# A change to a kernel

A Trainium2 kernel in raw Bass. Each change is traced through the code before it is run; then its result is given, and at the end why.

## The inputs

From the reference program:

~~~python
D_MODEL = 1024
BATCH = 1
SEQ = 1024
DEPTH = 1
HEAD_DIM = 64
H_GROUP = D_MODEL // 128
W_GROUP = H_GROUP * HEAD_DIM
N_GROUPS = 3
D_MIX = N_GROUPS * W_GROUP
D_IN = N_GROUPS * 4 * W_GROUP + H_GROUP
CHUNK = 64
N_LEFT_CHUNKS = 8
BAND = (N_LEFT_CHUNKS + 1) * CHUNK
REL_CLIP = 128
Q_BLOCK = 128
EPS = 1e-6
kernel_name = "hymba_style_sb_chunk_fox_hybrid"
_drawn_inputs = setup_inputs
def setup_inputs(seed: int = 0) -> dict:
    key = jax.random.key(seed)
    ks = jax.random.split(key, 10)
    f32 = jnp.float32
    x = jax.random.normal(ks[0], (BATCH, SEQ, D_MODEL), f32)
    norm_g = 1.0 + 0.02 * jax.random.normal(ks[1], (DEPTH, D_MODEL), f32)
    w_in = jax.random.normal(ks[2], (DEPTH, D_MODEL, D_IN), f32) * D_MODEL ** -0.5
    b_forget = 3.0 + 0.5 * jax.random.normal(ks[3], (DEPTH, H_GROUP), f32)
    q_norm_ch = 1.0 + 0.02 * jax.random.normal(ks[4], (DEPTH, HEAD_DIM), f32)
    k_norm_ch = 1.0 + 0.02 * jax.random.normal(ks[5], (DEPTH, HEAD_DIM), f32)
    q_norm_fox = 1.0 + 0.02 * jax.random.normal(ks[6], (DEPTH, HEAD_DIM), f32)
    k_norm_fox = 1.0 + 0.02 * jax.random.normal(ks[7], (DEPTH, HEAD_DIM), f32)
    rel_bias = 0.5 * jax.random.normal(ks[8], (DEPTH, H_GROUP, 2 * REL_CLIP + 1), f32)
    w_out = jax.random.normal(ks[9], (DEPTH, D_MIX, D_MODEL), f32) * D_MIX ** -0.5
    return {"x": x, "norm_g": norm_g, "w_in": w_in, "b_forget": b_forget,
            "q_norm_ch": q_norm_ch, "k_norm_ch": k_norm_ch,
            "q_norm_fox": q_norm_fox, "k_norm_fox": k_norm_fox,
            "rel_bias": rel_bias, "w_out": w_out}
def setup_inputs(seed=0):
    import zlib
    import numpy as np
    out = dict(_drawn_inputs(seed))
    spreads = {}
    factors = {'norm_g': 6.671,
     'q_norm_ch': 8.0,
     'k_norm_ch': 8.0,
     'q_norm_fox': 8.0,
     'k_norm_fox': 8.0,
     'rel_bias': 3.834}
    for name, (base, spread) in spreads.items():
        noise = np.random.default_rng([zlib.crc32(name.encode()), seed]).standard_normal(out[name].shape)
        drawn = base * np.exp(spread * noise) if base else spread * noise
        out[name] = __import__('jax').numpy.asarray(drawn.astype(out[name].dtype))
    for name, factor in factors.items():
        out[name] = (out[name] * factor).astype(out[name].dtype)
    return out
~~~

## The kernel

This version passes the check below. Parts that the changes do not touch are left out, as marked.

~~~python
from contextlib import ExitStack
import numpy as np
import concourse.bass as bass
from concourse import mybir
F32 = mybir.dt.float32
F32R = mybir.dt.float32r
ALU = mybir.AluOpType
ACT = mybir.ActivationFunctionType
AX = mybir.AxisListType
P = 128
SEQ = 1024
DM = 1024
HD = 64
HG = 8
WG = HG * HD
NGROUP = 3
DMIX = NGROUP * WG
RELW = 257
CHUNK = 64
WIN = 5
EPS = 1e-6
BIG_NEG = -1e30
KT = DM // P
TT = SEQ // P
MT = DMIX // P
PAIRS = NGROUP * HG // 2
PPG = HG // 2
NB = PAIRS * 2 * TT
HALF = 512
RING = 3
REVW = P * WIN + P
def group(n):
    return n // (2 * TT * PPG)
def slot(n):
    return (n // TT) % 2
def window(n):
    b = n % TT
    return (max(0, b - WIN + 1), min(b + 1, WIN)) if group(n) == 1 else (0, b + 1)
def score_parts(n):
    k0, nb = window(n)
    w = nb * P
    if w <= HALF:
        return 0, [(0, k0 * P, max(w, 256))]
    off = 256 if w == 640 else 0
    return off, [(off, k0 * P, HALF - off), (HALF, k0 * P + HALF - off, w + off - HALF)]
def chunks(n):
    nb = window(n)[1]
    return [(c, min(4, nb - c)) for c in range(0, nb, 4)]
CHUNK0 = [0]
for _n in range(NB):
    CHUNK0.append(CHUNK0[-1] + len(chunks(_n)))
def plan():
    steps = [("square", 0), ("square", 1)]
    for t in range(TT):
        steps.append(("x", t))
        if t + 2 < TT:
            steps.append(("square", t + 2))
        if t < 4:
            steps += [("weights", 0, 2 * t), ("weights", 0, 2 * t + 1)]
        if t >= 4:
            steps += [("project", 0, t - 4, 0, KT), ("raw", 0, t - 4)]
    for t in range(4, TT):
        steps += [("project", 0, t, 0, KT), ("raw", 0, t)]
    steps += [("norm", 0, 0), ("norm", 0, 1), ("heads", 0, 0, 0), ("vgate", 0, 0, 0)]
    steps += [("weights", 1, k) for k in range(KT - 2)]
    steps.append(("forget", 0))
    for n in range(NB + 3):
        j, r = divmod(n, 2 * TT)
        parts = []
        if n < NB and j + 1 < PAIRS:
            at, end = UNIT0[r], UNIT0[r + 1]
            while at < end:
                t, k = divmod(at, KT)
                k1 = min(KT, k + end - at)
                if not parts and k1 - k == end - at:
                    k1 = (k + k1 + 1) // 2
                parts.append([("project", j + 1, t, k, k1)] + ([("raw", j + 1, t)] if k1 == KT else []))
                at += k1 - k
        if n < NB:
            steps.append(("scores", n))
        if parts:
            steps += parts[0]
        if 2 <= n < NB + 2:
            steps.append(("values", n - 2))
        if n >= 3:
            steps.append(("fold", n - 3))
        if 1 <= n < NB + 1:
            steps.append(("turn", n - 1))
        for p in parts[1:]:
            steps += p
        if n >= NB:
            continue
        if r == 0:
            if j:
                steps.append(("norm", j, 1))
            if j + 1 < PAIRS:
                steps += [("weights", j + 1, KT - 2), ("weights", j + 1, KT - 1)]
        if r == 1:
            steps += [("heads", j, 0, 1), ("vgate", j, 0, 1), ("vgate", j, 1, 0)]
        if r == 3:
            steps.append(("heads", j, 1, 0))
        if r == 4:
            steps.append(("vgate", j, 1, 1))
        if r == 5:
            steps.append(("heads", j, 1, 1))
        if j + 1 < PAIRS:
            if r in (9, 15) and j + 1 >= PPG:
                steps.append(("stats", j + 1, r // 15))
            if r == 10:
                steps.append(("norm", j + 1, 0))
            if r == 11:
                steps += [("heads", j + 1, 0, 0), ("vgate", j + 1, 0, 0)]
        if 13 <= r and j + 2 < PAIRS:
            steps += [("weights", j + 2, k) for k in (2 * (r - 13), 2 * (r - 13) + 1)]
        if r < MT and j + 1 == PAIRS:
            steps += [("wout", 0, r)]
    steps.append(("mixed", 0))
    for t in range(TT):
        if t + 1 < TT:
            steps.append(("mixed", t + 1))
        steps.append(("out", t))
    return steps
UNITS = [0, 6, 5, 5, 4, 4, 3, 3, 7, 6, 5, 5, 4, 4, 3, 0]
UNIT0 = [sum(UNITS[:r]) for r in range(2 * TT + 1)]
assert UNIT0[-1] == KT * TT
PLAN = plan()
def turns_of(step):
    if step[0] == "x":
        return 2
    if step[0] == "heads":
        return 1
    if step[0] == "turn":
        return len(chunks(step[1]))
    if step[0] == "fold":
        return 1
    if step[0] == "mixed":
        return MT // 4
    return 0
TURN0, HI0 = {}, {}
_t = _h = 0
for _s in PLAN:
    TURN0[_s], HI0[_s] = _t, _h
    _t += turns_of(_s)
    _h += turns_of(_s) if _s[0] != "fold" else 0
VGATE = {s[1:]: i for i, s in enumerate(s for s in PLAN if s[0] == "vgate")}
NORM = {s[1:]: i for i, s in enumerate(s for s in PLAN if s[0] == "norm")}
NORM_A = 2 * PPG
def wchunk(step):
    if step[0] == "weights":
        return step[1] * KT + step[2]
    return PAIRS * KT + 2 * step[2]
def build(nc, x, norm_g, w_in, b_forget, q_norm_ch, k_norm_ch, q_norm_fox, k_norm_fox, rel_bias, w_out, out):
    decay_d = nc.dram_tensor("decay_scratch", (HG, SEQ), F32).ap()
    rev_d = nc.dram_tensor("bias_scratch", (HG, REVW), F32).ap()
    skew_d = nc.dram_tensor("skew_scratch", (HG, P, REVW), F32).ap()
    mix_d = nc.dram_tensor("mixed_scratch", (SEQ, DMIX), F32).ap()
    with ExitStack() as ctx:
        def sb(name, shape, dt=F32):
            return ctx.enter_context(nc.sbuf_tensor(name, shape, dt))
        def sem(name):
            return ctx.enter_context(nc.semaphore(name))
# ... lines 162 to 168 left out
        raw = sb("raw", [P, TT, HALF])
# ... lines 170 to 173 left out
        zbuf = sb("zbuf", [P, 2, SEQ])
        rbuf = sb("rbuf", [P, 2, SEQ + 1])
        bias = sb("bias", [P, 2, SEQ])
        pt = sb("pt", [P, RING, 4, 2, P], F32R)
        mo = sb("mo", [P, 2, TT, HD])
        ident = sb("ident", [P, P])
# ... lines 180 to 191 left out
        psS = ctx.enter_context(nc.psum_tensor("psS", [P, 2, 2 * HALF], F32))
        psT = ctx.enter_context(nc.psum_tensor("psT", [P, 2, HALF], F32))
        psO = ctx.enter_context(nc.psum_tensor("psO", [P, HALF], F32))
        psP = ctx.enter_context(nc.psum_tensor("psP", [P, HALF], F32))
# ... lines 196 to 208 left out
        s_turn = sem("s_turn")
        s_hi = sem("s_hi")
        s_evac = sem("s_evac")
        s_proj = sem("s_proj")
        s_wk = sem("s_wk")
        s_raw = sem("s_raw")
        s_sq = sem("s_sq")
# ... lines 216 to 230 left out
        s_pv = sem("s_pv")
# ... lines 232 to 257 left out
        xt = [raw[:, 2 * i:2 * i + 2, :].rearrange("p a b -> p (a b)") for i in range(4)]
        def by_head(w):
            return w.rearrange("p (h f c) -> p f h c", h=2, f=4)
        def part(f, s, u):
            return raw[:, 4 * u:4 * u + 4, (4 * s + f) * HD:(4 * s + f + 1) * HD]
        def nslot(n):
            a = 2 * TT * PPG
            return min(n, a), max(0, n - a)
        def last_turn(step):
            return TURN0[step] + turns_of(step)
        def bias_loads(n):
            return n // (2 * TT) - PPG + 1
        block = ctx.enter_context(nc.Block())
        @block.sync
        def _(sp):
            def load_mixed(t):
                if t % 4 == 0:
                    sp.wait_ge(s_mo[t // 2], 16 * PAIRS)
                    sp.wait_ge(s_mo[t // 2 + 1], 16 * PAIRS)
                if t >= 2:
                    sp.wait_ge(s_turn, last_turn(("mixed", t - 2)))
                sp.dma_start(mixin[:, (t % 2) * DMIX:(t % 2 + 1) * DMIX],
                             mix_d[t * P:(t + 1) * P, :]).then_inc(s_mx[t % 2], 16)
                if t < 2:
                    sp.wait_ge(s_turn, last_turn(("turn", NB - 2 + t)))
                else:
                    sp.wait_ge(s_res, t - 1)
                sp.dma_start(zbuf[:, t % 2, :], x[0, t * P:(t + 1) * P, :]).then_inc(s_xr[t % 2], 16)
            def load_weights(c):
                if c < PAIRS * KT:
                    j, k = divmod(c, KT)
                    g, jj = divmod(j, PPG)
                    src = w_in[0, k * P:(k + 1) * P, g * 4 * WG:(g + 1) * 4 * WG].rearrange(
                        "p (f c) -> p f c", f=4)[:, :, jj * P:(jj + 1) * P]
# ... lines 292 to 314 left out
            for step in PLAN:
                if step[0] == "x" and step[1] + 4 < TT:
                    t = step[1] + 4
                    sp.wait_ge(s_turn, 2 * (t - 3))
                    sp.dma_start(xt[t % 4], x[0, t * P:(t + 1) * P, :]).then_inc(s_x[t % 4], 16)
                if step == ("x", 4):
# ... lines 321 to 408 left out
        def _(act):
# ... lines 410 to 412 left out
            for step in PLAN:
# ... lines 414 to 423 left out
                if kind == "x":
                    t = step[1]
                    for u in range(2):
                        m = TURN0[step] + u
                        act.wait_ge(s_turn, m + 1)
                        nc.scalar.activation(hT[0][:, 4 * u:4 * u + 4, t * P:(t + 1) * P],
                                             psT[:, m % 2, :].rearrange("p (k q) -> p k q", k=4),
                                             ACT.Copy).then_inc(s_hi, 1)
                if kind == "forget":
                    act.wait_ge(s_wf, 16)
                    nc.scalar.activation(wf_hl[0], wf_raw, ACT.Copy).then_inc(s_fa, 1)
                    act.wait_ge(s_fd, 3)
                    nc.scalar.activation(f_rows[2], f_rows[1], ACT.Abs).then_inc(s_fa, 1)
# ... lines 437 to 440 left out
                if kind in ("weights", "wout"):
                    for i in range(1 if kind == "weights" else 2):
                        c = wchunk(step) + i
                        if kind == "weights":
                            dst = by_head(wpair[0][:, step[2], :])
                            src = wraw[:, c % 3, :].rearrange("p (f h c) -> p f h c", f=4, h=2)
                            if step[1]:
                                act.wait_ge(s_wk, KT * (step[1] - 1) + step[2] + 1)
                        else:
                            dst = wo[0][:, step[2], i * HALF:(i + 1) * HALF]
                            src = wraw[:, c % 3, :]
                            if step[2] == 0:
                                act.wait_ge(s_wk, KT * PAIRS)
                        act.wait_ge(s_wld[c % 3], 16 * (c // 3 + 1))
                        nc.scalar.activation(dst, src, ACT.Copy).then_inc(s_whi, 1)
                if kind == "raw":
                    _, j, t = step
# ... lines 458 to 460 left out
                    else:
                        act.wait_ge(s_wk, KT * (j + 1))
                    if t % 4 == 0 and j:
                        act.wait_ge(s_vlo, VGATE[j - 1, 1, t // 4] + 1)
# ... lines 465 to 467 left out
                            act.wait_ge(s_qc, norms)
                        else:
                            act.wait_ge(s_qn, norms - NORM_A)
                    if j == 0:
                        act.wait_ge(s_turn, 2 * (t // 2 + 5))
                    nc.scalar.activation(raw[:, t, :], psP[:, :], ACT.Copy).then_inc(s_raw, 1)
                if kind == "stats":
                    _, j, u = step
                    act.wait_ge(s_turn, last_turn(("heads", j - 1, 1, u)))
                    nc.scalar.activation(qks[:, :, 4 * u:4 * u + 4, :, :].rearrange("p s t f c -> p t s (f c)"),
                                         raw[:, 4 * u:4 * u + 4, :].rearrange("p t (s c) -> p t s c", s=2)[:, :, :, 0:P],
                                         ACT.Square).then_inc(s_sq, 1)
                if kind == "heads":
                    _, j, s, u = step
                    g = j // PPG
                    m = TURN0[step]
                    cols = slice(u * HALF, (u + 1) * HALF)
                    last = (j - 1) * 2 * TT + (s + 1) * TT
                    if j:
                        act.wait_ge(s_scores, last)
                    else:
                        act.wait_ge(s_fd, 1)
                    act.wait_ge(s_turn, m + 1)
                    nc.scalar.activation(stack[0:HD, s, 0, cols], psT[0:HD, m % 2, :], ACT.Copy,
                                         scale=gain[0:HD, g:g + 1])
                    nc.scalar.activation(stack[0:HD, s, 1, cols], psT[HD:P, m % 2, :], ACT.Copy,
                                         scale=gain[HD:P, g:g + 1])
                    nc.scalar.activation(stack[HD:P, s, 2, cols], psT[HD:P, m % 2, :], ACT.Copy,
                                         scale=gain[HD:P, g:g + 1]).then_inc(s_hi, 1)
                if kind == "vgate":
                    _, j, s, u = step
                    last = (j - 1) * 2 * TT + (s + 1) * TT
                    if j:
                        act.wait_ge(s_pv, CHUNK0[last])
                    nc.scalar.activation(vst[:, s, 4 * u:4 * u + 4, 0:HD], part(2, s, u), ACT.Copy).then_inc(s_vhi, 1)
                    if j:
                        act.wait_ge(s_evac, last_turn(("fold", last - TT + 4 * u + 3)))
                    nc.scalar.activation(gate[:, s, 4 * u:4 * u + 4, :], part(3, s, u), ACT.Tanh,
                                         scale=0.5).then_inc(s_ge, 1)
                if kind == "scores":
                    n = step[1]
                    off, _ = score_parts(n)
                    w = window(n)[1] * P
                    src = psS[:, n % 2, off:off + w]
                    q = n % 4
                    if group(n) == 0:
                        if n >= 2:
                            act.wait_ge(s_turn, last_turn(("turn", n - 2)))
                        else:
                            act.wait_ge(s_fd, 4)
                        act.wait_ge(s_scores, n + 1)
                        nc.scalar.activation(zbuf[:, n % 2, 0:w], src, ACT.Sigmoid)
                        nc.scalar.activation(rbuf[:, n % 2, 0:w], src, ACT.Sigmoid, scale=-1.0).then_inc(s_sig, 1)
                    else:
                        act.wait_ge(s_nm, nslot(n)[1] + 1)
                        if n >= 4 + 2 * TT * PPG:
                            act.wait_ge(s_rd, nslot(n)[1] - 3)
                        nc.scalar.activation(zbuf[:, n % 2, 0:w], zbuf[:, n % 2, 0:w], ACT.Exp,
                                             bias=small[:, q, 1:2], accum_out=small[:, q, 2:3]).then_inc(s_exp, 1)
                if kind == "values":
                    n = step[1]
                    act.wait_ge(s_pv, CHUNK0[n + 1])
                    nc.scalar.activation(ocopy[:, :], psO[:, 0:P], ACT.Copy).then_inc(s_oc, 1)
                if kind == "turn":
                    n = step[1]
                    for u, (c, nb) in enumerate(chunks(n)):
                        m = TURN0[step] + u
                        ci = CHUNK0[n] + u
                        if ci >= RING:
                            act.wait_ge(s_pv, ci - RING + 1)
                        act.wait_ge(s_turn, m + 1)
                        nc.scalar.activation(pt[:, ci % RING, 0:nb, 0, :],
                                             psT[:, m % 2, 0:nb * P].rearrange("p (b q) -> p b q", b=nb),
                                             ACT.Copy).then_inc(s_hi, 1)
                if kind == "mixed":
                    t = step[1]
                    if t == 0:
                        act.wait_ge(s_scores, NB)
                    if t >= 2:
                        act.wait_ge(s_oacc, t - 1)
                    for u in range(MT // 4):
                        m = TURN0[step] + u
                        act.wait_ge(s_turn, m + 1)
                        nc.scalar.activation(mixT[t % 2][0][:, u * HALF:(u + 1) * HALF], psT[:, m % 2, :],
                                             ACT.Copy).then_inc(s_hi, 1)
        @block.vector
        def _(dve):
# ... lines 555 to 563 left out
            for step in PLAN:
# ... lines 565 to 573 left out
                if kind == "x":
                    t = step[1]
                    for u in range(2):
                        m = TURN0[step] + u
                        dve.wait_ge(s_hi, HI0[step] + u + 1)
                        ks, q = slice(4 * u, 4 * u + 4), slice(t * P, (t + 1) * P)
                        nc.vector.tensor_tensor(hT[1][:, ks, q], psT[:, m % 2, :].rearrange("p (k q) -> p k q", k=4),
                                                hT[0][:, ks, q].bitcast(F32), ALU.subtract).then_inc(s_evac, 1)
                if kind == "forget":
                    dve.wait_ge(s_fa, 1)
                    nc.vector.tensor_tensor(wf_hl[1], wf_raw, wf_hl[0].bitcast(F32), ALU.subtract).then_inc(s_fd, 1)
                    dve.wait_ge(s_f, 1)
                    nc.vector.tensor_scalar(f_rows[1], psS[0:HG, 0, :], bf[:, 0:1], -1.0, ALU.add,
# ... lines 587 to 604 left out
                if kind == "stats":
# ... lines 606 to 609 left out
                    for s in range(2):
                        ins = nc.vector.tensor_reduce(half[:, 8 * s:8 * s + 8], qks[:, s, 4 * u:4 * u + 4, :, :].rearrange(
                            "p t f c -> p (t f) c"), AX.X, ALU.add)
                    ins.then_inc(s_sum, 1)
                    dve.wait_ge(s_sum, i + 1)
                    nc.vector.tensor_scalar(half, half, 1.0 / HD, EPS, ALU.mult, ALU.add).then_inc(s_ss, 1)
                if kind == "norm" and step[1] >= PPG:
                    _, j, u = step
                    dve.wait_ge(s_rs, TT + NORM[j, u] - NORM_A + 1)
                    for s in range(2):
                        r = rs[:, 16 * u + 8 * s:16 * u + 8 * s + 8].rearrange("p (t f) -> p t f", f=2)
                        for f in range(2):
                            ins = nc.vector.tensor_tensor(qks[:, s, 4 * u:4 * u + 4, f, :], part(f, s, u),
                                                          r[:, :, f:f + 1].broadcast_to([P, TT // 2, HD]), ALU.mult)
                    ins.then_inc(s_qn, 1)
                if kind == "heads":
                    _, j, s, u = step
                    g = j // PPG
                    m = TURN0[step]
                    cols = slice(u * HALF, (u + 1) * HALF)
                    dve.wait_ge(s_hi, HI0[step] + 1)
                    nc.vector.scalar_tensor_tensor(
                        out=stack[HD:P, s, 0, cols], in0=psT[0:HD, m % 2, :], scalar=gain[0:HD, g:g + 1],
# ... lines 633 to 636 left out
                    nc.vector.scalar_tensor_tensor(
                        out=stack[0:HD, s, 2, cols], in0=psT[HD:P, m % 2, :], scalar=gain[HD:P, g:g + 1],
                        in1=stack[HD:P, s, 2, cols].bitcast(F32), op0=ALU.mult, op1=ALU.subtract
                    ).then_inc(s_evac, 1)
                if kind == "vgate":
                    _, j, s, u = step
                    i = VGATE[j, s, u]
                    dve.wait_ge(s_vhi, i + 1)
                    nc.vector.tensor_tensor(vst[:, s, 4 * u:4 * u + 4, HD:P], part(2, s, u),
                                            vst[:, s, 4 * u:4 * u + 4, 0:HD].bitcast(F32), ALU.subtract).then_inc(s_vlo, 1)
                    gh = gate[:, s, 4 * u:4 * u + 4, :]
                    dve.wait_ge(s_ge, i + 1)
                    nc.vector.scalar_tensor_tensor(out=gh, in0=gh, scalar=1.0, in1=part(3, s, u), op0=ALU.add,
                                                   op1=ALU.mult).then_inc(s_gate, 1)
                if kind == "scores":
# ... lines 652 to 662 left out
                        dve.wait_ge(s_rem, 2 * n + 2)
                        nc.vector.tensor_tensor(zbuf[:, n % 2, 0:w], zbuf[:, n % 2, 0:w],
                                                rbuf[:, n % 2, 1:w + 1], ALU.mult).then_inc(s_w, 1)
                    else:
                        i = nslot(n)[1]
                        if n % TT == 0:
                            dve.wait_ge(s_bias[slot(n)], 16 * bias_loads(n))
                            if group(n) == 1:
                                dve.wait_ge(s_corner, 2 * (n // TT - 2 * PPG + 1))
                        dve.wait_ge(s_turn, last_turn(("turn", n - 2)))
                        dve.wait_ge(s_scores, n + 1)
                        if i >= 4:
                            dve.wait_ge(s_exp, i - 3)
                        add = bias[:, slot(n), 0:w] if group(n) == 2 else bias[:, slot(n), P * WIN - w:P * WIN]
                        nc.vector.tensor_tensor_reduce(out=zbuf[:, n % 2, 0:w], in0=psS[:, n % 2, off:off + w],
                                                       in1=add, scale=1.0, scalar=-3.0e38, op0=ALU.add, op1=ALU.max,
                                                       accum_out=small[:, q, 0:1]).then_inc(s_z, 1)
                        dve.wait_ge(s_z, i + 1)
                        nc.vector.tensor_scalar(small[:, q, 1:2], small[:, q, 0:1], -1.0, None,
                                                ALU.mult).then_inc(s_nm, 1)
                if kind == "values":
                    n = step[1]
                    if n >= 2:
                        dve.wait_ge(s_turn, last_turn(("fold", n - 2)))
                    dve.wait_ge(s_oc, n + 1)
                    nc.vector.tensor_tensor(osum[:, n % 2, :], psO[:, P:2 * P], ocopy[:, :], ALU.add).then_inc(s_os, 1)
                if kind == "turn":
                    n = step[1]
                    for u, (c, nb) in enumerate(chunks(n)):
                        m = TURN0[step] + u
                        ci = CHUNK0[n] + u
                        dve.wait_ge(s_hi, HI0[step] + u + 1)
                        nc.vector.tensor_tensor(pt[:, ci % RING, 0:nb, 1, :],
                                                psT[:, m % 2, 0:nb * P].rearrange("p (b q) -> p b q", b=nb),
                                                pt[:, ci % RING, 0:nb, 0, :].bitcast(F32),
                                                ALU.subtract).then_inc(s_evac, 1)
                if kind == "fold":
                    n = step[1]
                    b = n % TT
                    s = slot(n)
                    m = TURN0[step]
                    if b % 4 == 0:
                        if n >= 2 * TT:
                            dve.wait_ge(s_mo[2 * (b // 4) + s], 16 * (n // (2 * TT)))
                        dve.wait_ge(s_gate, VGATE[n // (2 * TT), s, b // 4] + 1)
                    if group(n):
# ... lines 709 to 711 left out
                        dve.wait_ge(s_rd, i + 1)
                    dve.wait_ge(s_turn, m + 1)
                    src = psT[:, m % 2, 0:HD]
                    if group(n):
                        nc.vector.scalar_tensor_tensor(out=mo[:, s, b, :], in0=src, scalar=small[:, n % 4, 3:4],
                                                       in1=gate[:, s, b, :], op0=ALU.mult,
                                                       op1=ALU.mult).then_inc(s_evac, 1)
                    else:
                        nc.vector.tensor_tensor(mo[:, s, b, :], src, gate[:, s, b, :], ALU.mult).then_inc(s_evac, 1)
                if kind == "mixed":
                    t = step[1]
                    for u in range(MT // 4):
                        m = TURN0[step] + u
                        dve.wait_ge(s_hi, HI0[step] + u + 1)
                        nc.vector.tensor_tensor(mixT[t % 2][1][:, u * HALF:(u + 1) * HALF], psT[:, m % 2, :],
                                                mixT[t % 2][0][:, u * HALF:(u + 1) * HALF].bitcast(F32),
                                                ALU.subtract).then_inc(s_evac, 1)
                if kind == "out":
                    t = step[1]
                    dve.wait_ge(s_oacc, t + 1)
                    dve.wait_ge(s_xr[t % 2], 16 * (t // 2 + 1))
                    if t < 2:
                        dve.wait_ge(s_w, 2 * TT * PPG)
                    else:
                        dve.wait_ge(s_out[t % 2], 16 * (t // 2))
# ... lines 737 to 739 left out
        def _(pe):
            pe.wait_ge(s_const, 11)
            for step in PLAN:
                kind = step[0]
                if kind == "x":
                    t = step[1]
                    pe.wait_ge(s_xn, t + 1)
                    for u in range(2):
                        m = TURN0[step] + u
                        if m >= 2:
                            pe.wait_ge(s_evac, m - 1)
                        for i in range(4):
                            ins = nc.tensor.transpose(psT[:, m % 2, i * P:(i + 1) * P],
                                                      xt[t % 4][:, (4 * u + i) * P:(4 * u + i + 1) * P], ident[:, :])
                        ins.then_inc(s_turn, 1)
                if kind == "forget":
                    pe.wait_ge(s_fd, 2)
                    pe.wait_ge(s_evac, 2 * TT)
                    for u in range(2):
# ... lines 759 to 764 left out
                if kind == "project":
# ... lines 766 to 771 left out
                    for k in range(k0, k1):
                        if t == 0:
                            pe.wait_ge(s_wlo, KT * j + k + 1)
                        for q, (a, b) in enumerate(((0, 0), (0, 1), (1, 0))):
                            ins = nc.tensor.matmul(psP[:, :], hT[a][:, k, t * P:(t + 1) * P], wpair[b][:, k, :],
                                                   start=(k == 0 and q == 0), stop=(k == KT - 1 and q == 2))
                        if t == TT - 1:
                            ins.then_inc(s_wk, 1)
                    if k1 == KT and t < TT - 1:
                        ins.then_inc(s_proj, 1)
                if kind == "heads":
                    _, j, s, u = step
                    m = TURN0[step]
                    if j < PPG:
                        pe.wait_ge(s_qc, NORM[j, u] + 1)
                    else:
                        pe.wait_ge(s_qn, NORM[j, u] - NORM_A + 1)
                    pe.wait_ge(s_evac, m - 1)
                    for i in range(4):
                        t = 4 * u + i
                        ins = nc.tensor.transpose(psT[:, m % 2, i * P:(i + 1) * P],
                                                  qks[:, s, t, :, :].rearrange("p f c -> p (f c)"), ident[:, :])
                    ins.then_inc(s_turn, 1)
                if kind == "scores":
                    n = step[1]
                    s, b = slot(n), n % TT
                    if b % 4 == 0:
                        pe.wait_ge(s_evac, last_turn(("heads", n // (2 * TT), s, b // 4)))
                    if n >= 2:
                        a, bc = nslot(n - 1)
                        if group(n - 2):
                            pe.wait_ge(s_z, bc)
                        else:
                            pe.wait_ge(s_sig, a)
                    elif n == 0:
                        pe.wait_ge(s_fd, 3)
                    qs = stack[:, s, 0, b * P:(b + 1) * P]
                    off, parts = score_parts(n)
                    for pi, (col, key, w) in enumerate(parts):
# ... lines 811 to 815 left out
                        if masked:
                            end = off + P * (b + 1) if b else 256
                            m0 = (1 if b else 1 + P) - (group(n) == 2)
                            ins = nc.tensor.matmul(psS[:, n % 2, end - 256:end], identr[:, :], mask[:, m0:m0 + 256],
                                                   start=False, stop=True)
                    ins.then_inc(s_scores, 1)
                if kind == "values":
                    n = step[1]
                    s = slot(n)
                    k0, total = window(n)
                    if n % 4 == 0:
                        pe.wait_ge(s_vlo, VGATE[n // (2 * TT), s, n % TT // 4] + 1)
                    if n:
                        pe.wait_ge(s_os, n)
                    for u, (c, nb) in enumerate(chunks(n)):
                        ci = CHUNK0[n] + u
                        pe.wait_ge(s_evac, TURN0[("turn", n)] + u + 1)
                        for i in range(nb):
                            ins = nc.tensor.matmul(psO[:, 0:2 * P], vst[:, s, k0 + c + i, :],
                                                   pt[:, ci % RING, i, :, :], start=(c + i == 0),
                                                   stop=(c + i == total - 1))
                        ins.then_inc(s_pv, 1)
                if kind == "turn":
                    n = step[1]
                    a, bc = nslot(n + 1)
                    if group(n):
                        pe.wait_ge(s_exp, bc)
                    else:
                        pe.wait_ge(s_w, a)
                    for u, (c, nb) in enumerate(chunks(n)):
                        m = TURN0[step] + u
                        pe.wait_ge(s_evac, m - 1)
                        for i in range(nb):
                            ins = nc.tensor.transpose(psT[:, m % 2, i * P:(i + 1) * P],
                                                      zbuf[:, n % 2, (c + i) * P:(c + i + 1) * P], ident[:, :])
                        ins.then_inc(s_turn, 1)
                if kind == "fold":
                    n = step[1]
                    m = TURN0[step]
                    pe.wait_ge(s_os, n + 1)
                    pe.wait_ge(s_evac, m - 1)
                    nc.tensor.matmul(psT[:, m % 2, 0:HD], osum[:, n % 2, :], foldm[:, :], start=True,
                                     stop=True).then_inc(s_turn, 1)
                if kind == "mixed":
                    t = step[1]
                    pe.wait_ge(s_mx[t % 2], 16 * (t // 2 + 1))
                    for u in range(MT // 4):
                        m = TURN0[step] + u
                        pe.wait_ge(s_evac, m - 1)
                        for i in range(4):
                            c = (t % 2) * DMIX + (4 * u + i) * P
                            ins = nc.tensor.transpose(psT[:, m % 2, i * P:(i + 1) * P], mixin[:, c:c + P], ident[:, :])
                        ins.then_inc(s_turn, 1)
                if kind == "out":
                    t = step[1]
                    pe.wait_ge(s_evac, last_turn(("mixed", t)))
                    if t == 0:
                        pe.wait_ge(s_wlo, PAIRS * KT + 2 * MT)
                        pe.wait_ge(s_z, NB - 2 * TT * PPG)
                    if t >= 2:
                        pe.wait_ge(s_res, t - 1)
                    for c in range(2):
                        for k in range(MT):
                            for q, (a, b) in enumerate(((0, 0), (0, 1), (1, 0))):
                                ins = nc.tensor.matmul(psS[:, t % 2, c * HALF:(c + 1) * HALF],
                                                       mixT[t % 2][a][:, k * P:(k + 1) * P],
                                                       wo[b][:, k, c * HALF:(c + 1) * HALF],
                                                       start=(k == 0 and q == 0), stop=(k == MT - 1 and q == 2))
                    ins.then_inc(s_oacc, 1)
_INS = ["x", "norm_g", "w_in", "b_forget", "q_norm_ch", "k_norm_ch", "q_norm_fox", "k_norm_fox", "rel_bias", "w_out"]
def kernel(**inputs):
# ... lines 887 to 892 left out
    for name in _INS:
        a = _np.ascontiguousarray(inputs[name])
        arrays[f"in_{name}_dram"] = a
        args.append(nc.dram_tensor(f"in_{name}_dram", a.shape, _mybir.dt.from_np(a.dtype), kind="ExternalInput").ap())
    args.append(nc.dram_tensor("out_0_dram", (1, SEQ, DM), _mybir.dt.float32, kind="ExternalOutput").ap())
# ... lines 898 to 901 left out
~~~

## The check

Each version is built for the chip and then run in the instruction-level simulator with its race detector on. The run must end, and the outputs must be finite and agree with the reference within bounds. A version can fail by a data race, a semaphore race, a deadlock, NaN or inf, wrong values, a read of memory that it has not written, or a refusal by the build. The simulator fills memory that was never written with NaN and refuses most reads of bytes that still belong to an earlier tile.

## Change 1, to the kernel above

~~~diff
--- before.py
+++ after.py
@@ -49,6 +49,33 @@
 CHUNK0 = [0]
 for _n in range(NB):
     CHUNK0.append(CHUNK0[-1] + len(chunks(_n)))
+def extras(j, r):
+    found = []
+    if r == 0:
+        if j:
+            found.append([("norm", j, 1)])
+        if j + 1 < PAIRS:
+            found.append([("weights", j + 1, KT - 2), ("weights", j + 1, KT - 1)])
+    if r == 1:
+        found += [[("heads", j, 0, 1)], [("vgate", j, 0, 1), ("vgate", j, 1, 0)]]
+    if r == 3:
+        found.append([("heads", j, 1, 0)])
+    if r == 4:
+        found.append([("vgate", j, 1, 1)])
+    if r == 5:
+        found.append([("heads", j, 1, 1)])
+    if j + 1 < PAIRS:
+        if r in (9, 15) and j + 1 >= PPG:
+            found.append([("stats", j + 1, r // 15)])
+        if r == 10:
+            found.append([("norm", j + 1, 0)])
+        if r == 11:
+            found += [[("heads", j + 1, 0, 0)], [("vgate", j + 1, 0, 0)]]
+    if 13 <= r and j + 2 < PAIRS:
+        found.append([("weights", j + 2, k) for k in (2 * (r - 13), 2 * (r - 13) + 1)])
+    if r < MT and j + 1 == PAIRS:
+        found.append([("wout", 0, r)])
+    return found
 def plan():
     steps = [("square", 0), ("square", 1)]
     for t in range(TT):
@@ -66,61 +93,34 @@
     steps.append(("forget", 0))
     for n in range(NB + 3):
         j, r = divmod(n, 2 * TT)
-        parts = []
-        if n < NB and j + 1 < PAIRS:
-            at, end = UNIT0[r], UNIT0[r + 1]
-            while at < end:
-                t, k = divmod(at, KT)
-                k1 = min(KT, k + end - at)
-                if not parts and k1 - k == end - at:
-                    k1 = (k + k1 + 1) // 2
-                parts.append([("project", j + 1, t, k, k1)] + ([("raw", j + 1, t)] if k1 == KT else []))
-                at += k1 - k
+        items = []
         if n < NB:
-            steps.append(("scores", n))
-        if parts:
-            steps += parts[0]
+            items.append([("scores", n)])
+        if n >= 3:
+            items.append([("fold", n - 3)])
         if 2 <= n < NB + 2:
-            steps.append(("values", n - 2))
-        if n >= 3:
-            steps.append(("fold", n - 3))
+            items.append([("values", n - 2)])
         if 1 <= n < NB + 1:
-            steps.append(("turn", n - 1))
-        for p in parts[1:]:
-            steps += p
-        if n >= NB:
-            continue
-        if r == 0:
-            if j:
-                steps.append(("norm", j, 1))
-            if j + 1 < PAIRS:
-                steps += [("weights", j + 1, KT - 2), ("weights", j + 1, KT - 1)]
-        if r == 1:
-            steps += [("heads", j, 0, 1), ("vgate", j, 0, 1), ("vgate", j, 1, 0)]
-        if r == 3:
-            steps.append(("heads", j, 1, 0))
-        if r == 4:
-            steps.append(("vgate", j, 1, 1))
-        if r == 5:
-            steps.append(("heads", j, 1, 1))
-        if j + 1 < PAIRS:
-            if r in (9, 15) and j + 1 >= PPG:
-                steps.append(("stats", j + 1, r // 15))
-            if r == 10:
-                steps.append(("norm", j + 1, 0))
-            if r == 11:
-                steps += [("heads", j + 1, 0, 0), ("vgate", j + 1, 0, 0)]
-        if 13 <= r and j + 2 < PAIRS:
-            steps += [("weights", j + 2, k) for k in (2 * (r - 13), 2 * (r - 13) + 1)]
-        if r < MT and j + 1 == PAIRS:
-            steps += [("wout", 0, r)]
+            items += [[("turn", n - 1, u)] for u in range(len(chunks(n - 1)))]
+        if n < NB:
+            items += extras(j, r)
+        at, units = (UNIT0[r], UNITS[r]) if n < NB and j + 1 < PAIRS else (0, 0)
+        done = 0
+        for i, item in enumerate(items):
+            steps += item
+            until = (i + 1) * units // len(items) if i + 1 < len(items) else units
+            while done < until:
+                t, k = divmod(at + done, KT)
+                k1 = min(KT, k + until - done)
+                steps += [("project", j + 1, t, k, k1)] + ([("raw", j + 1, t)] if k1 == KT else [])
+                done += k1 - k
     steps.append(("mixed", 0))
     for t in range(TT):
         if t + 1 < TT:
             steps.append(("mixed", t + 1))
         steps.append(("out", t))
     return steps
-UNITS = [0, 6, 5, 5, 4, 4, 3, 3, 7, 6, 5, 5, 4, 4, 3, 0]
+UNITS = [4, 4, 5, 5, 5, 4, 4, 3, 5, 5, 5, 4, 4, 4, 3, 0]
 UNIT0 = [sum(UNITS[:r]) for r in range(2 * TT + 1)]
 assert UNIT0[-1] == KT * TT
 PLAN = plan()
@@ -130,7 +130,7 @@
     if step[0] == "heads":
         return 1
     if step[0] == "turn":
-        return len(chunks(step[1]))
+        return 1
     if step[0] == "fold":
         return 1
     if step[0] == "mixed":
@@ -265,6 +265,8 @@
             return min(n, a), max(0, n - a)
         def last_turn(step):
             return TURN0[step] + turns_of(step)
+        def turned(n):
+            return last_turn(("turn", n, len(chunks(n)) - 1))
         def bias_loads(n):
             return n // (2 * TT) - PPG + 1
         block = ctx.enter_context(nc.Block())
@@ -279,7 +281,7 @@
                 sp.dma_start(mixin[:, (t % 2) * DMIX:(t % 2 + 1) * DMIX],
                              mix_d[t * P:(t + 1) * P, :]).then_inc(s_mx[t % 2], 16)
                 if t < 2:
-                    sp.wait_ge(s_turn, last_turn(("turn", NB - 2 + t)))
+                    sp.wait_ge(s_turn, turned(NB - 2 + t))
                 else:
                     sp.wait_ge(s_res, t - 1)
                 sp.dma_start(zbuf[:, t % 2, :], x[0, t * P:(t + 1) * P, :]).then_inc(s_xr[t % 2], 16)
@@ -512,7 +514,7 @@
                     q = n % 4
                     if group(n) == 0:
                         if n >= 2:
-                            act.wait_ge(s_turn, last_turn(("turn", n - 2)))
+                            act.wait_ge(s_turn, turned(n - 2))
                         else:
                             act.wait_ge(s_fd, 4)
                         act.wait_ge(s_scores, n + 1)
@@ -529,16 +531,16 @@
                     act.wait_ge(s_pv, CHUNK0[n + 1])
                     nc.scalar.activation(ocopy[:, :], psO[:, 0:P], ACT.Copy).then_inc(s_oc, 1)
                 if kind == "turn":
-                    n = step[1]
-                    for u, (c, nb) in enumerate(chunks(n)):
-                        m = TURN0[step] + u
-                        ci = CHUNK0[n] + u
-                        if ci >= RING:
-                            act.wait_ge(s_pv, ci - RING + 1)
-                        act.wait_ge(s_turn, m + 1)
-                        nc.scalar.activation(pt[:, ci % RING, 0:nb, 0, :],
-                                             psT[:, m % 2, 0:nb * P].rearrange("p (b q) -> p b q", b=nb),
-                                             ACT.Copy).then_inc(s_hi, 1)
+                    _, n, u = step
+                    nb = chunks(n)[u][1]
+                    m = TURN0[step]
+                    ci = CHUNK0[n] + u
+                    if ci >= RING:
+                        act.wait_ge(s_pv, ci - RING + 1)
+                    act.wait_ge(s_turn, m + 1)
+                    nc.scalar.activation(pt[:, ci % RING, 0:nb, 0, :],
+                                         psT[:, m % 2, 0:nb * P].rearrange("p (b q) -> p b q", b=nb),
+                                         ACT.Copy).then_inc(s_hi, 1)
                 if kind == "mixed":
                     t = step[1]
                     if t == 0:
@@ -669,7 +671,7 @@
                             dve.wait_ge(s_bias[slot(n)], 16 * bias_loads(n))
                             if group(n) == 1:
                                 dve.wait_ge(s_corner, 2 * (n // TT - 2 * PPG + 1))
-                        dve.wait_ge(s_turn, last_turn(("turn", n - 2)))
+                        dve.wait_ge(s_turn, turned(n - 2))
                         dve.wait_ge(s_scores, n + 1)
                         if i >= 4:
                             dve.wait_ge(s_exp, i - 3)
@@ -687,15 +689,15 @@
                     dve.wait_ge(s_oc, n + 1)
                     nc.vector.tensor_tensor(osum[:, n % 2, :], psO[:, P:2 * P], ocopy[:, :], ALU.add).then_inc(s_os, 1)
                 if kind == "turn":
-                    n = step[1]
-                    for u, (c, nb) in enumerate(chunks(n)):
-                        m = TURN0[step] + u
-                        ci = CHUNK0[n] + u
-                        dve.wait_ge(s_hi, HI0[step] + u + 1)
-                        nc.vector.tensor_tensor(pt[:, ci % RING, 0:nb, 1, :],
-                                                psT[:, m % 2, 0:nb * P].rearrange("p (b q) -> p b q", b=nb),
-                                                pt[:, ci % RING, 0:nb, 0, :].bitcast(F32),
-                                                ALU.subtract).then_inc(s_evac, 1)
+                    _, n, u = step
+                    nb = chunks(n)[u][1]
+                    m = TURN0[step]
+                    ci = CHUNK0[n] + u
+                    dve.wait_ge(s_hi, HI0[step] + 1)
+                    nc.vector.tensor_tensor(pt[:, ci % RING, 0:nb, 1, :],
+                                            psT[:, m % 2, 0:nb * P].rearrange("p (b q) -> p b q", b=nb),
+                                            pt[:, ci % RING, 0:nb, 0, :].bitcast(F32),
+                                            ALU.subtract).then_inc(s_evac, 1)
                 if kind == "fold":
                     n = step[1]
                     b = n % TT
@@ -829,26 +831,26 @@
                         pe.wait_ge(s_os, n)
                     for u, (c, nb) in enumerate(chunks(n)):
                         ci = CHUNK0[n] + u
-                        pe.wait_ge(s_evac, TURN0[("turn", n)] + u + 1)
+                        pe.wait_ge(s_evac, last_turn(("turn", n, u)))
                         for i in range(nb):
                             ins = nc.tensor.matmul(psO[:, 0:2 * P], vst[:, s, k0 + c + i, :],
                                                    pt[:, ci % RING, i, :, :], start=(c + i == 0),
                                                    stop=(c + i == total - 1))
                         ins.then_inc(s_pv, 1)
                 if kind == "turn":
-                    n = step[1]
+                    _, n, u = step
+                    c, nb = chunks(n)[u]
+                    m = TURN0[step]
                     a, bc = nslot(n + 1)
                     if group(n):
                         pe.wait_ge(s_exp, bc)
                     else:
                         pe.wait_ge(s_w, a)
-                    for u, (c, nb) in enumerate(chunks(n)):
-                        m = TURN0[step] + u
-                        pe.wait_ge(s_evac, m - 1)
-                        for i in range(nb):
-                            ins = nc.tensor.transpose(psT[:, m % 2, i * P:(i + 1) * P],
-                                                      zbuf[:, n % 2, (c + i) * P:(c + i + 1) * P], ident[:, :])
-                        ins.then_inc(s_turn, 1)
+                    pe.wait_ge(s_evac, m - 1)
+                    for i in range(nb):
+                        ins = nc.tensor.transpose(psT[:, m % 2, i * P:(i + 1) * P],
+                                                  zbuf[:, n % 2, (c + i) * P:(c + i + 1) * P], ident[:, :])
+                    ins.then_inc(s_turn, 1)
                 if kind == "fold":
                     n = step[1]
                     m = TURN0[step]
~~~

### Trace

1. The hunks in order.
 - `extras(j, r)`: new function returning the steps that the tail of `plan` appended. Steps only.
 - `plan`: each iteration builds `items`; `fold` now precedes `values`, `turn` becomes `("turn", n-1, u)`, and `project`/`raw` pieces follow items. Touches psT order, psP, `raw`, `wpair`.
 - `UNITS`: new split over r, with 4 units at r = 0.
 - `turns_of`: a turn step counts 1.
 - `turned(n)`: the last chunk's turn count. Used in `load_mixed`, ACT scores and DVE scores (`zbuf` reuse).
 - ACT, DVE and PE `turn`: one chunk each, touching `pt`, psT, `s_hi`, `s_evac`, `s_turn`.
 - PE `values`: waits on `last_turn(("turn", n, u))`.

2. Does the split keep the plan well formed? UNITS adds to 4+4+5+5+5+4+4+3 = 34, plus 5+5+5+4+4+4+3+0 = 30, so 64 = KT*TT and the assert holds. The running totals after each r are 4, 8, 13, 18, 23, 27, 31, 34, 39, 44, 49, 53, 57, 61, 64, 64. At r = 0, j = 0 the items are scores(0) and weights(1,6),(1,7): after item 0, `until` = 1*4//2 = 2, so `project 1,0,0..2`; after the last, 2..4. At n = NB to NB+2 `units` is 0 and `extras` is not called. The steps of `extras` match the removed ones in conditions and order. `k1 = min(KT, ...)` cuts pieces at t boundaries, and `raw` follows each k1 == 8.

3. Are turn numbers consistent across engines? TURN0 and HI0 are built from PLAN with 1 per turn step, and all engines walk PLAN. For a two-chunk n, `("turn",n,0)` gets m and `("turn",n,1)` gets m+1, contiguous or not. PE waits `s_evac, m - 1`, so turn m-2, the last user of bank m%2, is evacuated. ACT waits `s_turn, m + 1`; DVE waits `s_hi, HI0[step] + 1`, the count after this step's one copy, as HI0 skips only folds. The counts agree, and psT's two banks never have PE writing while ACT or DVE reads the same one.

4. Does `fold` before `values` make a cycle? Iteration n is scores(n), fold(n-3), values(n-2), turn(n-1,·). PE fold(n-3) waits `s_os, n - 2`, met by DVE values(n-3) in iteration n-1. DVE fold then waits PE's fold; DVE values(n-2) waits turn count of fold(n-4), iteration n-1. PE values(n-2) waits `s_os, n-2` and the evacuation of turn(n-2,u), also iteration n-1. `osum[:, n % 2]` is thus overwritten only after fold two earlier read it. At n = 3: fold(0) needs s_os 1 from values(0) at n = 2. At NB+2 only fold(NB-1) remains, needing values(NB-1) at NB+1. No backward edge appears.

5. Can the three-slot `pt` ring jam against the new order? ACT turn waits `s_pv, ci - RING + 1`. With two chunks per n', the second chunk ci needs chunk ci-3, which is chunk 0 of values(n'-1). In iteration n, n' = n-1, and values(n-2) precedes it on PE. The next fold waits for evacuation of turns already unblocked by that values step. One-chunk tiles need older chunks only where ring distance demands it, and those are earlier too. Closed by the `values` item standing before the `turn` items.

6. Is `zbuf` safe with a split turn? Both chunks of n wait on the full `s_exp`/`s_w` count from `nslot(n + 1)`. The next writer of slot n%2, scores n+2, waits `turned(n)`, the count after the last chunk: for nb = 5, chunk (4,1), u = 1. `load_mixed` uses `turned(NB-2+t)` likewise. A wait on only the first chunk would race, but the index is `len(chunks(n)) - 1`.

7. Earlier projection: does pair j+1 have its weights? At r = 0 units 0..3 need weights k 0..3 of j+1; k 0..5 were made at r = 13..15 of the previous pair (or in the prologue `range(KT - 2)` for pair 1). k 6, 7 are made at r = 0, and the units reaching k 4..7 are at r = 1. PE waits `s_wlo, KT * j + k + 1` in any case, so a late weight only stalls.
 Reuse: weights(j+2,0),(j+2,1) at r = 13 wait `s_wk` for units 56 and 57. At r = 13 items are scores, fold, values, two turns (nb = 5 for n-1) and weights; `until` runs 0,1,2,2,3, so 60 units are done before the weights item. At r = 14 k 2,3 need 60 units, and 61 stand before r = 14 begins. At r = 15 k 4,5 need 62, and 64 are done. ACT therefore waits only on PE work already earlier in the plan.

8. Is `raw` overwritten while pair j still reads it? raw(j+1,0) needs 8 units, reached at the end of r = 1. At r = 1 the last item is `[("vgate", j, 0, 1), ("vgate", j, 1, 0)]`; the item before gives at most `(len-1)*4//len` = 3 more units, 7 in total. So raw(j+1,0) follows vgate(j,1,0), and its ACT wait is `s_vlo, VGATE[j - 1, 1, t // 4] + 1`. Placed before that vgate it would have deadlocked ACT. raw(j+1,4) comes at unit 40, r = 9, after vgate(j,1,1) at r = 4. The DVE gate step also reads `part(3, s, u)` after its s_vlo increment; the lines between the printed waits of `raw` are left out, and this wait set is not changed by the diff, so nothing further is concluded there. Norm waits on s_qc/s_qn are printed, and norm(j,1) is at r = 0, earlier.

9. Are `raw` readers late enough? stats(j+1,0) is at r = 9 and norm(j+1,0) at r = 10; unit 32 falls in r = 7 (31 to 34). heads and vgate(j+1,0,0) are at r = 11. stats(j+1,1) is at r = 15; unit 64 falls at r = 14. All rows are written in time, and heads(j,1,0), heads(j,1,1) at r = 3 and 5 still precede the `qks` rewrite.

10. psP: a single accumulation at a time, cut between k pieces with `start` at k 0 and `stop` at k 7. Interposed matmuls and transposes go to psS, psO and psT. The Trainium skill's PSUM page says `first_mm` clears bits over the output's own 2 KiB bank; psP is a whole bank, so the open group keeps its bits. The project wait lines are left out (partly left out: kernel, load_weights) and their step form is unchanged.

11. vgate's waits: (j,1,0) at r = 1 wants `CHUNK0[16j]`, values(16j-1), which is an earlier item of that same iteration; (j,1,1) at r = 4 wants fold(16j-1), at r = 2. (j+1,0,0) at r = 11 wants fold(16j+3), r = 6. All precede. Fold's gate wait for n = 16j+8 (r = 11) uses vgate(j,1,0) from r = 1.

12. Weighing: no printed wait points forward in the plan on ACT, DVE or PE, all counters follow the same PLAN, and operands and engines are unaltered. The riskiest new access is raw(j+1,0) at r = 1 against vgate(j,1,0); the `until` rule that holds the last unit to the last item, with the s_vlo wait, closes it for `part(2, s, u)`. Residual risk is an unseen line keyed on the two-field turn step. The forecast is a pass.

Verdict before the run: it passes the check (chance of passing: 90 in 100).

### Result

The version failed with a data race.

~~~text
RaceCondition: Single-core race (core 0)
READ(raw) without proper synchronization with prior op WRITE(raw) which is Activation instruction #574, but this READ is only synchronized with Activation instructions through #573.
Prior Instruction I-1979 : ACT Activation wait:S[s_wk]>=48 out=[dt.float32@raw_set+3584:[[4096, 128], [1, 512]]] in=[dt.float32@psP_set:[[512, 128], [1, 512]], 0, 1, 0] func=ActivationFunctionType.Copy  update:S[s_raw]++1
Current Instruction I-1992 : ACT Activation wait:S[s_turn]>=205 out=[dt.float32@qks_set+512:[[2048, 128], [128, 4], [1024, 2], [1, 128]]] in=[dt.float32@raw_set+2048:[[4096, 128], [256, 8], [1, 128]], 0, 1, 0] func=ActivationFunctionType.Square  update:S[s_sq]++1
~~~

## Trying a fix

The write is ACT `raw(5,7)`: `s_wk` 48 = KT*6, offset 3584 = 7*HALF. The read is `stats(5,1)`, rows 4 to 7; its only wait, `s_turn` >= 205, orders the transposes of `heads(4,1,1)` and not this ACT copy. Formerly r = 15 had `values` before `fold`: `ocopy` followed `raw`, DVE `values` waited `s_oc`, DVE `fold` then raised `s_evac`, PE released the second turn chunk, and ACT waited for it. The change puts `fold` before `values`, so that return path is lost, and also places `raw` after the r = 14 weights, whose `s_whi` had covered it. `stats` needs completion of its four rows: `s_raw` >= TT*j + 4*u + 4, here 48. Waiting there keeps the new plan and also covers u = 0. For `vgate`, the preceding `heads` wait likely covers the rows.

~~~diff
--- before.py
+++ after.py
@@ -477,4 +477,5 @@
                     _, j, u = step
                     act.wait_ge(s_turn, last_turn(("heads", j - 1, 1, u)))
+                    act.wait_ge(s_raw, TT * j + 4 * u + 4)
                     nc.scalar.activation(qks[:, :, 4 * u:4 * u + 4, :, :].rearrange("p s t f c -> p t s (f c)"),
                                          raw[:, 4 * u:4 * u + 4, :].rearrange("p t (s c) -> p t s c", s=2)[:, :, :, 0:P],
~~~

Each `raw` step adds one to `s_raw`, in order of pair and row, so the new count is reached exactly when the last row read by `stats` has landed. Those copies stand earlier on ACT, so the wait cannot deadlock, and for u = 1 later increments follow it in program order. Main risks are an unseen second user of the count, or another ordering in the group 2 pairs that relied on `values` before `fold`; pairs up to j = 4 ran nearly through. Chance of passing: 84 in 100.

The patched version passed the check.

The run confirms that waiting for the 48th `raw` copy orders the rows that `stats` reads, and that no later order in the plan failed; the patched version was not run on a chip. It cures the fault. It gives up only ACT running `stats` ahead of the completion of those copies, and the new plan stays whole. The remark on `vgate`, and `s_whi` as cover for `raw`, rest on left-out lines. No other printed place needs mending.

## Why change 1 failed

The rule, as the message shows it for ACT: program order between two activations does not order a read after a write; ACT needs a wait on something that follows the write's completion, or an explicit drain. Before change 1 that order came by accident, through the `values`, `fold` and second `turn` chunk of the next iteration. On a chip (not run), four ACT activations stand between the pair. The Trainium skill's page "VectorE: DVE Perf Modes" has its stale reads on adjacent operations, and reports one intervening operation as enough only for DVE, so harm is unclear.

The trace in hindsight. Step 9 went wrong: "All rows are written in time". It compared r = 14 with r = 15 in the plan and took ACT issue order for completion. It never quoted the stats wait, `act.wait_ge(s_turn, last_turn(("heads", j - 1, 1, u)))`, which names nothing about `raw`. Step 4 examined fold before values for a cycle and for the reuse of `osum`, not for the orderings that the old sequence carried.

The printed code showed it. At r = 14 the three units over six items give `until` = 0, 1, 1, 2, 2, 3, so raw(5,7) lands after the weights. At r = 15 PE's turn(78,1) waits only for evacuations through fold(76), now ahead of values(77), and for exp(78), issued before raw. ACT's `s_pv` wait there needs only chunk 0 of values(77) on PE, which rests on the `s_os` of values(76) and the `s_evac` of turn(77,0), neither of which follows raw. Step 12's "no printed wait points forward" excludes a deadlock, not a race. The patched version passed with the new order of steps intact.

To carry over. When a change reorders steps in a shared plan, trace for each unguarded same-engine write and later read which wait proves the write complete, be it a direct one on the write's own semaphore, as in the patch, or a chain through other engines, and whether it survives the new order.
